# A change to a kernel

A Trainium2 kernel in Tile. Each change is traced through the code before it is run; then its result is given, and at the end why.

## The inputs

From the reference program:

~~~python
D_MODEL = 1024
BATCH = 1
SEQ = 512
DEPTH = 1
DEC_BATCH = 1
DEC_SEQ = 2048
PAST_LEN = 128
N_HEADS = 8
QK_NOPE = 64
QK_ROPE = 32
V_DIM = 64
Q_RANK = 256
KV_RANK = 128
ATTN_W = N_HEADS * V_DIM
Q_BLOCK = 128
ROPE_THETA = 10000.0
SSM_W = D_MODEL // 2
SSM_GROUP = 16
SSM_GROUPS = SSM_W // SSM_GROUP
SSM_STATE = 64
N_DIR = 2
DT_MIN = 1e-3
DT_MAX = 1e-1
IN_W = Q_RANK + KV_RANK + QK_ROPE + SSM_W
MIX_W = ATTN_W + SSM_W
D_FF = 4 * D_MODEL
EPS = 1e-6
kernel_name = "hymba_s5_mla_encoder"
_first_inputs = setup_inputs
_narrow_inputs = setup_inputs
~~~

The reference program's inputs, by name, type and shape:

~~~text
x_prompt: float32 [1, 512, 1024]
x_sample: float32 [1, 2048, 1024]
norm1_g: float32 [1, 1024]
w_in: float32 [1, 1024, 928]
q_norm_g: float32 [1, 256]
w_uq: float32 [1, 256, 768]
kv_norm_g: float32 [1, 128]
w_ukv: float32 [1, 128, 1024]
lam_re: float32 [1, 2, 32, 64]
lam_im: float32 [1, 2, 32, 64]
log_dt: float32 [1, 2, 32]
b_re: float32 [1, 2, 32, 64, 16]
b_im: float32 [1, 2, 32, 64, 16]
c_re: float32 [1, 2, 32, 16, 64]
c_im: float32 [1, 2, 32, 16, 64]
d_skip: float32 [1, 512]
w_glu: float32 [1, 512, 512]
b_glu: float32 [1, 512]
attn_out_g: float32 [1, 512]
ssm_out_g: float32 [1, 512]
w_out: float32 [1, 1024, 1024]
norm2_g: float32 [1, 1024]
w_mlp1: float32 [1, 1024, 4096]
w_mlp2: float32 [1, 4096, 1024]
final_g: float32 [1024]
~~~

## The kernel

This version passes the check below. Parts that the changes do not touch are left out, as marked.

~~~python
from contextlib import ExitStack
import numpy as np
import concourse.bass as bass
import concourse.tile as tile
from concourse import mybir
F32 = mybir.dt.float32
F32R = mybir.dt.float32r
AF = mybir.ActivationFunctionType
ALU = mybir.AluOpType
AX = mybir.AxisListType
PSUM = bass.MemoryType.PSUM
D = 1024
TP, TS = 512, 2048
T = TP + TS
NB = T // 512
H = 8
G = 32
EPS = 1e-6
SCALE = 1.0 / float(np.sqrt(96.0))
NJ = 322
FF = 4096
NG = 2
ENG = mybir.EngineType
ATT_COST = 1.2
MANUAL = (ENG.PE, ENG.Activation, ENG.DVE, ENG.Pool, ENG.SP)
def order(n):
    return np.arange(n).reshape(n // 8, 8).T.reshape(-1)
def result(gen):
    while True:
        try:
            next(gen)
        except StopIteration as e:
            return e.value
class Weights:
    DMA, HI, LO = 6, 3, 2
    def __init__(self, build, pool, raw_pool, srcs):
        self.build, self.pool, self.raw_pool, self.srcs = build, pool, raw_pool, srcs
        self.raw, self.tiles = {}, {}
        self.n = [0, 0, 0]
        self.used = 0
    def pump(self):
        b = self.build
        lim = [min(self.used + k + 1, len(self.srcs)) for k in (self.DMA, self.HI, self.LO)]
        for i in range(self.n[2], lim[2]):
            self.cast(i)
            wh, wl = self.tiles[i]
            b.lo(wl, self.raw.pop(i), wh, self.srcs[i][1])
            self.n[2] = i + 1
        for i in range(self.n[1], lim[1]):
            self.cast(i)
        for i in range(self.n[0], lim[0]):
            self.load(i)
    def cast(self, i):
        if i < self.n[1]:
            return
        self.load(i)
        wh = self.pool.tile([128, 4, 128], F32R, tag="wh", name="wh")
        wl = self.pool.tile([128, 4, 128], F32R, tag="wl", name="wl")
        self.build.hi(wh, self.raw[i])
        self.tiles[i] = (wh, wl)
        self.n[1] = i + 1
    def load(self, i):
        if i < self.n[0]:
            return
        raw = self.raw_pool.tile([128, 4, 128], F32, tag="wr", name="wr")
        self.build.dma(raw, self.srcs[i][0])
        self.raw[i] = raw
        self.n[0] = i + 1
    def take(self):
        self.pump()
        self.used += 1
        return self.tiles.pop(self.used - 1)
class Build:
    def __init__(self, tc, ins, outs):
        self.tc, self.nc, self.i, self.o = tc, tc.nc, ins, outs
    def dma(self, out, in_):
        self.nc.sync.dma_start(out=out, in_=in_)
    def hi(self, out, in_, **kw):
        self.nc.scalar.activation(out, in_, AF.Copy, **kw)
    def lo(self, out, in_, hi, eng=None):
        (eng or self.nc.vector).tensor_tensor(out, in_, hi.bitcast(F32), ALU.subtract)
    def mm3(self, ps, wh, wl, xh, xl, start=True, stop=True):
        mm = self.nc.tensor.matmul
        mm(ps, wh, xh, start=start, stop=False)
        mm(ps, wh, xl, start=False, stop=False)
        mm(ps, wl, xh, start=False, stop=stop)
    def pool(self, es, side, name, bufs, psum=False):
        kw = {"space": PSUM} if psum else {}
        return es.enter_context(self.tc.tile_pool(name=name, bufs=bufs, side=side, **kw))
    def constants(self, pool):
        nc = self.nc
        self.ones = pool.tile([128, 128], F32, name="ones")
        nc.vector.memset(self.ones, 1.0)
        self.ident = pool.tile([128, 128], F32, name="ident")
        self.dma(self.ident, self.i["ident"])
        self.mhalf = pool.tile([128, 1], F32, name="mhalf")
        nc.vector.memset(self.mhalf, -0.5)
        self.gains = pool.tile([128, 36], F32, name="gains")
        self.dma(self.gains, self.i["gains"])
        gn = self.gains
        self.g1, self.g2, self.gf = gn[:, 0:8], gn[:, 8:16], gn[:, 16:24]
        self.gm, self.gq, self.gkv = gn[:, 24:32], gn[:, 32:34], gn[:, 34:35]
    def rstd(self, sq, dim, ps_pool, sp, ptag):
        nc = self.nc
        n = sq.shape[-1] // 128
        st = ps_pool.tile([128, n], F32, tag=ptag, name="stat")
        for j in range(n):
            nc.tensor.matmul(st[:, j:j + 1], sq[:, 128 * j:128 * j + 128], self.ones[:, 0:1], start=True, stop=True)
        c = sp.tile([128, n], F32, tag="stcol", name="stcol")
        nc.vector.tensor_scalar(c, st, 1.0 / dim, EPS, ALU.mult, ALU.add)
        yield
        nc.gpsimd.tensor_tensor(c, c, self.mhalf[:, 0:1].to_broadcast([128, n]), ALU.pow)
        yield
        yield
        r = ps_pool.tile([128, 128 * n], F32, tag=ptag, name="rstd")
        for j in range(n):
            nc.tensor.matmul(r[:, 128 * j:128 * j + 128], c[:, j:j + 1].to_broadcast([128, 128]), self.ident,
                             start=True, stop=True)
        return r
    def load_w(self, pool, raw_pool, name, nk, cols, step):
        wh = pool.tile([128, nk, cols], F32R, name=name + "h")
        wl = pool.tile([128, nk, cols], F32R, name=name + "l")
        for k in range(0, nk, step):
            raw = raw_pool.tile([128, step, cols], F32, tag="wraw", name="wraw")
            self.dma(raw, self.i[name][:, k:k + step])
            self.hi(wh[:, k:k + step], raw)
            self.lo(wl[:, k:k + step], raw, wh[:, k:k + step])
        return wh, wl
    def split_x(self, x, xh, xl, k):
        self.hi(xh[:, k], x, scale=self.g1[:, k:k + 1])
        self.nc.vector.scalar_tensor_tensor(xl[:, k], x, self.g1[:, k:k + 1], xh[:, k].bitcast(F32),
                                            ALU.mult, ALU.subtract)
    def ssum(self, x, n, sp, tag):
        nc = self.nc
        w = x.shape[-1]
        sq = sp.tile([128, n, w], F32, tag=tag, name=tag)
        for k in range(n):
            nc.scalar.activation(sq[:, k], x[:, k], AF.Square)
        m = n
        while m > 1:
            m //= 2
            nc.gpsimd.tensor_tensor(sq[:, 0:m], sq[:, 0:m], sq[:, m:2 * m], ALU.add)
        return sq[:, 0]
    def project_in(self, es, name, tiles, nt, xbufs, hbufs, stats, cost):
        nc = self.nc
        S = "right"
        wp = self.pool(es, S, name + "w", 1)
        rp = self.pool(es, S, name + "r", 2)
        xr = self.pool(es, S, name + "x", xbufs)
        xp = self.pool(es, S, name + "h", hbufs)
        op = self.pool(es, S, name + "o", 3)
        pm = self.pool(es, S, name + "p", 3 if stats else 2, True)
        if stats:
            sp = self.pool(es, S, name + "s", 1)
            pst = self.pool(es, S, name + "q", 1, True)
        wh, wl = self.load_w(wp, rp, name, 8, tiles[-1][0] + tiles[-1][1], 1)
        yield 0.0
        for t0 in range(0, T, nt):
            b = t0 // 512
            o_ = slice(t0 % 512, t0 % 512 + nt)
            xh, xl = [], []
            if stats:
                x = xr.tile([128, 8, nt], F32, tag="x", name="x")
                for k in range(0, 8, 4):
                    self.dma(x[:, k:k + 4], self.i["xT"][:, k:k + 4, t0:t0 + nt])
                xs = [x[:, k] for k in range(8)]
            else:
                xs = []
                for k in range(0, 8, 2):
                    x = xr.tile([128, 2, nt], F32, tag="x", name="x")
                    self.dma(x, self.i["xT"][:, k:k + 2, t0:t0 + nt])
                    xs += [x[:, 0], x[:, 1]]
            for k in range(8):
                h_ = xp.tile([128, nt], F32R, tag="xh", name="xh")
                l_ = xp.tile([128, nt], F32R, tag="xl", name="xl")
                self.hi(h_, xs[k], scale=self.g1[:, k:k + 1])
                nc.vector.scalar_tensor_tensor(l_, xs[k], self.g1[:, k:k + 1], h_.bitcast(F32),
                                               ALU.mult, ALU.subtract)
                xh.append(h_)
# ... lines 180 to 183 left out
            for c0, mm, store in tiles:
                ps = pm.tile([128, nt], F32, tag="mm", name="mm")
# ... lines 186 to 188 left out
                o = op.tile([128, nt], F32, tag="o", name="o")
# ... lines 190 to 192 left out
    def store_u(self, m):
        def store(t0, o):
            if t0 < TP:
                d = self.uT[m][:, t0 // 64:(t0 + o.shape[1]) // 64, 0:64]
                j = 64
            else:
                d = self.uT[m][:, (t0 - TP) // 256:(t0 - TP + o.shape[1]) // 256, 64:320]
                j = 256
            self.dma(d, o.rearrange("p (t j) -> p t j", j=j))
        return store
    def store_c(self, m, mm):
        def store(t0, o):
            c = t0 % 512
            self.dma(self.cT[t0 // 512][m, 0:mm, c:c + o.shape[1]], o)
        return store
    def phase_qkv(self, es):
        tc, nc = self.tc, self.nc
        S = "right"
# ... lines 211 to 218 left out
        def norm_split(src, n, gains, dim, tag):
            c = sp.tile([128, n, 512], F32, tag="c" + tag, name="c" + tag)
            self.dma(c, src.rearrange("m p t -> p m t"))
            sq = self.ssum(c, n, sp, "sq")
            r = result(self.rstd(sq, dim, pm, sp, "mm"))
            ch = sp.tile([128, n, 512], F32R, tag="ch" + tag, name="ch" + tag)
            cl = sp.tile([128, n, 512], F32R, tag="cl" + tag, name="cl" + tag)
            for k in range(n):
                nc.vector.scalar_tensor_tensor(c[:, k], c[:, k], gains[:, k:k + 1], r, ALU.mult, ALU.mult)
                self.hi(ch[:, k], c[:, k])
                self.lo(cl[:, k], c[:, k], ch[:, k])
            return ch, cl
        def put(ps, store):
            o = op.tile([128, 2, 512], F32R, tag="qk", name="qk")
            self.hi(o[:, 0], ps)
            self.lo(o[:, 1], ps, o[:, 0])
            store(o.bitcast(F32))
        for b in range(NB):
            tok = slice(b * 512, (b + 1) * 512)
            cq_t = sp.tile([128, 512], F32, tag="cos", name="cos")
            sn_t = sp.tile([128, 512], F32, tag="sin", name="sin")
            sk_t = sp.tile([64, 512], F32, tag="sik", name="sik")
# ... lines 241 to 245 left out
            kr = sp.tile([64, 512], F32, tag="kr", name="kr")
            self.dma(kr, self.cT[b][3, 0:64])
            t1 = sp.tile([32, 512], F32, tag="t1", name="t1")
            t2 = sp.tile([32, 512], F32, tag="t2", name="t2")
# ... lines 250 to 252 left out
            ko = op.tile([32, 2, 512], F32R, tag="qk", name="kro")
# ... lines 254 to 257 left out
            for m in range(4):
                ps = pm.tile([128, 512], F32, tag="mm", name="mm")
                self.mm3(ps, kvh[:, 0, cols(m)], kvl[:, 0, cols(m)], ckh[:, 0], ckl[:, 0])
                def store(o, m=m):
                    self.dma(self.Ks[b][2 * m:2 * m + 2], o)
                put(ps, store)
                yield 1.2
            for t in range(4):
                ps = pm.tile([128, 512], F32, tag="mm", name="mm")
                tt = slice(t * 128, (t + 1) * 128)
                self.mm3(ps, ckh[:, 0, tt], ckl[:, 0, tt], kvh[:, 0, 512:], kvl[:, 0, 512:])
                vo = op.tile([128, 4, 4, 64], F32R, tag="qk", name="vo")
# ... lines 270 to 275 left out
            for m in (4, 5, 0, 1, 2, 3):
                ps = pm.tile([128, 512], F32, tag="mm", name="mm")
# ... lines 278 to 280 left out
                    def store(o, m=m):
                        self.dma(self.Qs[b][2 * m:2 * m + 2, 0:64], o)
                    put(ps, store)
                else:
                    c_ = sp.tile([128, 512], F32, tag=f"rc{m}", name=f"rc{m}")
                    s_ = sp.tile([128, 512], F32, tag=f"rs{m}", name=f"rs{m}")
# ... lines 287 to 294 left out
                            def store(o, r_=r_):
                                self.dma(self.Qs[b][:, 64 + 16 * r_:80 + 16 * r_], o)
                            put(c_, store)
                yield 2.0
    def cmul(self, outr, outi, ar, ai, br, bi, t, engs, conj=False):
        e1, e2 = engs
        t1, t2 = t
        e1.tensor_tensor(t1, ar, br, ALU.mult)
        e2.tensor_tensor(t2, ai, bi, ALU.mult)
        e1.tensor_tensor(outr, t1, t2, ALU.add if conj else ALU.subtract)
        e2.tensor_tensor(t1, ai, br, ALU.mult)
        e1.tensor_tensor(t2, ar, bi, ALU.mult)
        e2.tensor_tensor(outi, t1, t2, ALU.subtract if conj else ALU.add)
    def ssm_prep(self, kp, tp):
        nc = self.nc
        V, S = nc.vector, nc.scalar
        def t32(name, pool=tp, n=32):
            return pool.tile([128, n], F32, name=name)
        par = tp.tile([128, 3, 32], F32, name="par")
# ... lines 314 to 330 left out
        V.scalar_tensor_tensor(r, q, -c3, r, ALU.mult, ALU.add)
        V.tensor_scalar(r, r, 3.1415925, -3.1415925, ALU.min, ALU.max)
        sn, cs = t32("sn"), t32("cs")
        S.activation(sn, r, AF.Sin)
# ... lines 335 to 337 left out
        P = tp.tile([128, 2, 32, 9], F32, name="P")
        tm = tp.tile([128, 2, 32, 16], F32, name="tm")
# ... lines 340 to 351 left out
        e8 = tp.tile([128, 2, 32], F32, name="e8")
        ca, sa = cs, sn
        for s in range(3):
            t1 = t32("sqa")
            dst_c, dst_s = (e8[:, 0], e8[:, 1]) if s == 2 else (t32(f"c{s}"), t32(f"s{s}"))
            V.tensor_tensor(t1, sa, sa, ALU.mult)
            V.tensor_tensor(dst_c, ca, ca, ALU.mult)
# ... lines 359 to 361 left out
        self.r8 = kp.tile([128, 32], F32, name="r8")
# ... lines 363 to 365 left out
        self.pin = kp.tile([128, 2, 32, 8], F32, name="pin")
        pw = tp.tile([128, 2, 32, 8], F32, name="pw")
# ... lines 368 to 371 left out
        self.pout = kp.tile([128, 2, 32, 8], F32, name="pout")
# ... lines 373 to 382 left out
        bf = tp.tile([128, 2, 32], F32, name="bf")
# ... lines 384 to 386 left out
        B = tp.tile([128, 2, 32, 16], F32, name="B")
        self.dma(B, self.i["Bm"])
        self.bb = kp.tile([128, 2, 32, 16], F32, name="bb")
# ... lines 390 to 392 left out
        self.C = kp.tile([128, 2, 32, 16], F32, name="C")
        self.dma(self.C, self.i["Cm"])
        self.nCi = kp.tile([128, 32, 16], F32, name="nCi")
        V.tensor_scalar(self.nCi, self.C[:, 1], -1.0, None, ALU.mult)
        self.Cz = kp.tile([128, 2, 32, 2, 16], F32, name="Cz")
# ... lines 398 to 402 left out
        self.Dc = kp.tile([128, 32], F32, name="Dc")
        self.dma(self.Dc, self.i["Dm"])
        self.mask = kp.tile([128, NJ], F32, name="mask")
        self.dma(self.mask, self.i["mask"])
        self.Es = kp.tile([128, 2, 32, 32], F32, name="Es")
        self.Ek = kp.tile([128, 4, 3, 32], F32, name="Ek")
        E, te = self.Es, tp.tile([128, 2, 32, 16], F32, name="te")
        st_ = tp.tile([128, 2, 32], F32, name="step")
# ... lines 411 to 415 left out
        while w < 512:
            if w < 32:
                bc = lambda c: st_[:, c].unsqueeze(2).to_broadcast([128, 32, w])
                self.cmul(E[:, 0, :, w:2 * w], E[:, 1, :, w:2 * w], E[:, 0, :, 0:w], E[:, 1, :, 0:w],
                          bc(0), bc(1), (te[:, 0, :, 0:w], te[:, 1, :, 0:w]), (V, nc.gpsimd))
            else:
                n = {32: 0, 64: 1, 128: 2, 256: 3}[w]
                V.tensor_copy(self.Ek[:, n, 0:2], st_)
                V.tensor_scalar(self.Ek[:, n, 2], st_[:, 1], -1.0, None, ALU.mult)
            t1, nx = t32("sqe"), tp.tile([128, 2, 32], F32, tag="nx", name="nx")
# ... lines 426 to 432 left out
    def ssm(self, es):
        tc, nc = self.tc, self.nc
        V, S, GP = nc.vector, nc.scalar, nc.gpsimd
        L = "left"
# ... lines 437 to 442 left out
        NU = 2
        Ub = [bp.tile([128, NJ], F32, name=f"U{n}") for n in range(NU)]
# ... lines 445 to 447 left out
        def prep(gb):
            gs = slice(NG * gb, NG * gb + NG)
            shp = [128, NG, 8, 16]
            tm = bp.tile([128, 2, NG, 8, 16], F32, tag="tm", name="tm")
            bh = lambda x: x.unsqueeze(3).to_broadcast(shp)
            bt = lambda x: x.unsqueeze(2).to_broadcast(shp)
            M = bp.tile([128, 2, NG, 8, 16], F32, tag="M", name="M")
            self.cmul(M[:, 0], M[:, 1], bh(self.pin[:, 0, gs]), bh(self.pin[:, 1, gs]),
                      bt(self.bb[:, 0, gs]), bt(self.bb[:, 1, gs]), (tm[:, 0], tm[:, 1]), (GP, GP))
            O = bp.tile([128, 2, NG, 8, 16], F32, tag="O", name="O")
# ... lines 458 to 466 left out
            Oh = wp.tile([128, 2, NG, 128], F32R, tag="Oh", name="Oh")
            Ol = wp.tile([128, 2, NG, 128], F32R, tag="Ol", name="Ol")
# ... lines 469 to 471 left out
            dd = bp.tile([128, NG, 16], F32, tag="dd", name="dd")
            V.tensor_tensor(dd, self.ident[:, 0:16].unsqueeze(1).to_broadcast([128, NG, 16]),
                            self.Dc[:, gs].unsqueeze(2).to_broadcast([128, NG, 16]), ALU.mult)
            ws = bp.tile([128, NG, 2, 16], F32, tag="ws", name="ws")
            kw = ps_y.tile([128, NG, 2, 16], F32, tag="y", name="kw")
# ... lines 477 to 485 left out
            W = self.Wd[gb]
# ... lines 487 to 490 left out
            Tr = bp.tile([128, NG, 128], F32, tag="Tr", name="Tr")
# ... lines 492 to 495 left out
            Th = wp.tile([128, NG, 128], F32R, tag="Th", name="Th")
            Tl = wp.tile([128, NG, 128], F32R, tag="Tl", name="Tl")
            self.hi(Th, Tr)
            self.lo(Tl, Tr, Th, GP)
            Mh = wp.tile([128, 2, NG, 128], F32R, tag="Mh", name="Mh")
            Ml = wp.tile([128, 2, NG, 128], F32R, tag="Ml", name="Ml")
            tr = ps_y.tile([128, 2, NG, 128], F32, tag="y", name="tr")
# ... lines 503 to 508 left out
        def front(gg):
            U = Ub[gg % NU]
# ... lines 511 to 514 left out
            Uh = gp.tile([128, NJ], F32R, tag="Uh", name="Uh")
            Ul = gp.tile([128, NJ], F32R, tag="Ul", name="Ul")
            self.hi(Uh, U)
            self.lo(Ul, U, Uh, GP)
            E = gp.tile([128, 3, NJ], F32, tag="E", name="E")
            GP.tensor_copy(E[:, 0:2, 0:32], self.Es[:, :, gg])
            te = bp.tile([128, 2, 2, 128], F32, tag="te", name="te")
            for n, w in enumerate((32, 64, 128, 256)):
                k = min(w, NJ - w)
                er, ei, en = (self.Ek[:, n, c, gg:gg + 1] for c in range(3))
                S.activation(te[:, 1, 0, 0:k], E[:, 1, 0:k], AF.Copy, scale=en)
# ... lines 526 to 529 left out
            dec = ps_d.tile([128, NJ], F32, tag="dec", name="dec")
            S.activation(dec, self.mask, AF.Copy, scale=self.r8[:, gg:gg + 1])
            return Uh, Ul, E, dec
        def core(gg, ws, fr):
# ... lines 534 to 538 left out
            St = ps_s.tile([128, 2, 512], F32, tag="S", name="S")
# ... lines 540 to 542 left out
            r1 = gp.tile([128, 2, NJ], F32, tag="r1", name="r1")
# ... lines 544 to 552 left out
            for c in (1, 0):
                f_, e_ = slice(c * NJ, c * NJ + NJ), c * NJ + NJ
                back = slice(e_ - 1, c * NJ - 1 if c else None, -1)
                V.tensor_tensor_scan(Yf[64:128, back], dec[64:128, ::-1], rf[64:128, back], 0.0,
                                     ALU.mult, ALU.add)
            Yv = Yf[:, 1:2 * NJ + 1].rearrange("p (c j) -> p c j", c=2)
            x1 = gp.tile([128, 2, NJ], F32, tag="x1", name="x1", bufs=1)
# ... lines 560 to 562 left out
            Xh = gp.tile([128, 2, NJ], F32R, tag="Xh", name="Xh")
            Xl = gp.tile([128, 2, NJ], F32R, tag="Xl", name="Xl")
            self.hi(Xh, Yv)
            self.lo(Xl, Yv, Xh)
            yp = ps_y.tile([128, NJ], F32, tag="y", name="yp")
# ... lines 568 to 570 left out
            ge = gp.tile([128, NJ], F32, tag="ge", name="ge")
# ... lines 572 to 586 left out
    def glu(self, es):
        tc, nc = self.tc, self.nc
        L = "left"
# ... lines 590 to 595 left out
        bg = wp.tile([128, 2, 4], F32, name="bg")
        self.dma(bg[:, 0], self.i["b_glu"])
        nc.vector.tensor_scalar(bg[:, 1], bg[:, 0], 0.5, None, ALU.mult)
        for b in range(NB):
            g = gp.tile([128, 4, 512], F32, tag="g", name="g")
            for m in range(4):
                gv = g[:, m].rearrange("p (t j) -> p t j", j=(64 if b == 0 else 256))
                for t in range(8 if b == 0 else 2):
                    tt, cols = (t, slice(0, 64)) if b == 0 else (2 * b - 2 + t, slice(64, 320))
                    self.dma(gv[:, t], self.gT[m][:, 7 - tt, cols])
            gh = gp.tile([128, 4, 512], F32R, tag="gh", name="gh")
            gl = gp.tile([128, 4, 512], F32R, tag="gl", name="gl")
            self.hi(gh, g)
            self.lo(gl, g, gh)
            for m in range(4):
                c = slice(128 * m, 128 * m + 128)
                ps = pm.tile([128, 512], F32, tag="mm", name="mm")
                for k in range(4):
                    self.mm3(ps, wh[:, k, c], wl[:, k, c], gh[:, k], gl[:, k], k == 0, k == 3)
                th = op.tile([128, 512], F32, tag="th", name="th")
                nc.scalar.activation(th, ps, AF.Tanh, scale=0.5, bias=bg[:, 1, m:m + 1])
                nc.vector.tensor_scalar(th, th, 0.5, 0.5, ALU.mult, ALU.add)
                so = op.tile([128, 512], F32, tag="so", name="so")
# ... lines 619 to 621 left out
    def attention(self, es):
        tc, nc = self.tc, self.nc
        V, S, GP, PE = nc.vector, nc.scalar, nc.gpsimd, nc.tensor
        R = "right"
# ... lines 626 to 632 left out
        Vt = [cp.tile([128, 16, 3, 64], F32R, name=f"V{n}") for n in range(2)]
        Kt = [cp.tile([97, 2, TS], F32R, name=f"K{n}") for n in range(2)]
        onesel = cp.tile([128, 2, 128], F32, name="onesel")
        for e in range(2):
            V.memset(onesel[:, e, 64 * (1 - e):64 * (1 - e) + 64], 1.0)
            V.memset(onesel[:, e, 64 * e:64 * e + 64], 0.0)
            V.tensor_copy(Vt[e][:, :, 0 if e else 2], self.ones[:, 0:64].unsqueeze(1).to_broadcast([128, 16, 64]))
            V.tensor_copy(Kt[e][96:97, 0], self.ones[96:97, 0:1].to_broadcast([1, TS]))
        prompt = [[(2 * p + e, 0, 512 * p, 4) for e in range(2)] for p in range(H // 2)]
        sample = [[(h, b, 0, 16) for b in qb] for qb in ((1, 2), (3, 4)) for h in range(H)]
        def load_k(h, kb, c0):
            c = slice(c0, c0 + 512)
            self.dma(Kt[h % 2][0:64, :, c].bitcast(F32), self.Ks[kb][h])
            self.dma(Kt[h % 2][64:96, :, c].bitcast(F32), self.Kr[kb])
        def load_v(h, kb, c0):
            e = h % 2
            self.dma(Vt[e][:, c0 // 128:c0 // 128 + 4, e:e + 2].bitcast(F32),
                     self.Vs[kb][:, :, h].rearrange("t p d -> p t d"))
        def load_q(job):
            q = qp.tile([97, 2, 1024], F32R, tag="q", name="q")
            for i, (h, b, _, _) in enumerate(job):
                self.dma(q[0:96, :, i * 512:i * 512 + 512].bitcast(F32), self.Qs[b][h])
            return q
        def load(job):
            h = job[0][0]
            load_k(h, 1, 0)
            q = load_q(job)
            for i in range(1, 4):
                load_k(h, 1 + i, 512 * i)
            return q
        def load_vs(job):
            for i in range(4):
                load_v(job[0][0], 1 + i, 512 * i)
        def maxpass(job, q):
            mx = ep.tile([128, 8, 4], F32, tag="mx", name="mx")
            nc_ = job[0][3] // 4
            for i in range(8):
                h, _, c0, _ = job[i // 4]
                for c in range(nc_):
                    ps = ps_m.tile([128, 512], F32, tag="m", name="m")
# ... lines 673 to 676 left out
            if nc_ > 1:
                m1 = ep.tile([128, 8], F32, tag="m1", name="m1")
                V.tensor_reduce(m1, mx, AX.X, ALU.max)
            else:
                m1 = mx[:, :, 0]
            yield
            ps = ps_m.tile([128, 512], F32, tag="m", name="mt")
            PE.transpose(ps[0:8, 0:128], m1, self.ident)
            nm = ep.tile([8, 128], F32R, tag="nm", name="nm")
# ... lines 686 to 689 left out
            def __init__(self, key, q, i):
                self.h, self.b, self.c0, self.n = key
                self.e, self.q, self.qs = self.h % 2, q, slice(512 * i, 512 * i + 512)
                self.prev = self.acc = self.A = None
        late, ready = [], []
        st = {"n": 0, "open": None, "fin": None, "free": -1, "done": 0}
        def tick(a=None, i=0):
            st["n"] += 1
            n = st["n"]
            if a is not None:
                k, q = Kt[a.e], a.q
                ks = slice(a.c0 + i * 128, a.c0 + (i + 1) * 128)
                ps = ps_s.tile([128, 512], F32, tag="s", name="s")
                PE.matmul(ps, k[0:96, 1, ks], q[0:96, 0, a.qs], start=True, stop=False)
                PE.matmul(ps, k[0:96, 0, ks], q[0:96, 1, a.qs], start=False, stop=False)
                PE.matmul(ps, k[0:97, 0, ks], q[0:97, 0, a.qs], start=False, stop=True)
                ph = pp.tile([128, 512], F32R, tag="ph", name="ph")
                pl = pp.tile([128, 512], F32R, tag="pl", name="pl")
                S.activation(ps, ps, AF.Exp, scale=SCALE)
                self.hi(ph, ps)
            yield
            if st["fin"] is not None:
                finish(st["fin"])
                st["fin"], st["open"], st["free"] = None, None, n
            for _ in range(2):
                if not ready or ready[0][0] >= n:
                    break
                _, o, j, h_, l_ = ready[0]
                if st["open"] is not o:
                    if st["open"] is not None or st["free"] >= n:
                        break
                    st["open"] = o
                    o.A = ps_a.tile([128, 512], F32, tag="A", name="A")
                    o.B = ps_a.tile([128, 512], F32, tag="B", name="B")
                ready.pop(0)
                v, t = Vt[o.e], o.c0 // 128 + j
                vb = v[:, t, 0:2] if o.e else v[:, t, 1:3]
                PE.matmul(o.A, v[:, t, o.e:o.e + 2].rearrange("p a d -> p (a d)"), h_,
                          start=(j == 0), stop=(j == o.n - 1))
                PE.matmul(o.B, vb.rearrange("p a d -> p (a d)"), l_, start=(j == 0), stop=False)
                if j == o.n - 1:
                    st["fin"] = o
                    break
            while late:
                o, j, ps_, h_, l_ = late.pop(0)
                self.lo(l_, ps_, h_)
                if j == 0:
                    o.prev = h_
                elif j == 1:
                    o.acc = ep.tile([128, 512], F32, tag="acc", name="acc", bufs=2)
                    GP.tensor_tensor(o.acc, o.prev.bitcast(F32), h_.bitcast(F32), ALU.add)
                else:
                    GP.tensor_tensor(o.acc, o.acc, h_.bitcast(F32), ALU.add)
                ready.append((n, o, j, h_, l_))
            if a is not None:
                late.append((a, i, ps, ph, pl))
        def finish(a):
            e = a.e
            PE.matmul(a.B, onesel[:, e], a.acc, start=False, stop=True)
            o_ = slice(64 * e, 64 * e + 64)
            x_ = slice(64 * (1 - e), 64 * (1 - e) + 64)
            al = ep.tile([128, 512], F32, tag="al", name="al")
            bt = ep.tile([128, 512], F32, tag="bt", name="bt")
            S.activation(al[o_], a.A[x_], AF.Copy)
            S.activation(bt, a.B, AF.Copy)
            V.tensor_tensor(al[o_], a.A[o_], al[o_], ALU.add)
            GP.tensor_tensor(al[o_], bt[o_], al[o_], ALU.add)
            self.dma(self.aT[a.b][64 * e:64 * e + 64, a.h // 2], al[o_])
            self.dma(self.sums[a.b][a.h:a.h + 1], bt[64 * (1 - e):64 * (1 - e) + 1])
            st["done"] += 1
            if st["done"] in (H, 3 * H, 5 * H):
                self.flags.add(f"att{st['done'] // (2 * H)}")
        def flush():
            while late or ready or st["fin"] is not None:
                result(tick())
                yield 0.6
        def run(job, q, nx, nq, late_v, begin):
            n, done = 2 * job[0][3], 0
            mp = maxpass(nx, nq) if nx else None
            n_max = 2 + 2 * nx[0][3] if nx else 0
            halves = [Half(key, q, i) for i, key in enumerate(job)]
            for s in range(n):
                if s == 6 and late_v:
                    load_vs(nx)
                t = tick(halves[s // job[0][3]], s % job[0][3])
                for x in (0.5, 1):
                    next(t, None)
                    while mp and done * (n - 2 - begin) < n_max * (s + x - begin):
                        next(mp, None)
                        done += 1
                    yield ATT_COST / 2
            for _ in mp or ():
                pass
        for h in range(H):
            load_k(h, 0, 512 * (h // 2))
        qs = {0: load_q(prompt[0])}
        for h in range(H):
            load_v(h, 0, 512 * (h // 2))
        jobs = prompt + sample
        np_ = len(prompt)
        result(maxpass(jobs[0], qs[0]))
        for j, job in enumerate(jobs):
            if j == np_:
                yield from flush()
                qs[j] = load(job)
                load_vs(job)
                result(maxpass(job, qs[j]))
                yield "manual"
            nx = jobs[j + 1] if j + 1 not in (np_, len(jobs)) else None
            if nx:
                qs[j + 1] = load(nx) if j >= np_ else load_q(nx)
            yield from run(job, qs.pop(j), nx, qs.get(j + 1), nx and j >= np_, 5 if j >= np_ else 0)
        yield from flush()
    def split(self, dst_h, dst_l, src, eng=None):
        self.hi(dst_h, src)
        self.lo(dst_l, src, dst_h, eng)
    def norm(self, xs, dim, pp):
        acc = self.mt.tile([128, 512], F32, tag="acc", name="acc", bufs=1)
        for k, x in enumerate(xs):
            self.add_square(acc, x, k)
            yield
        yield
        return (yield from self.rstd(acc, dim, pp, self.mt, "p"))
    def add_square(self, acc, x, k):
        if k == 0:
            self.nc.scalar.activation(acc, x, AF.Square)
            return
        t = self.mt.tile([128, 512], F32, tag="sq", name="sq", bufs=2)
        self.nc.scalar.activation(t, x, AF.Square)
        self.nc.gpsimd.tensor_tensor(acc, acc, t, ALU.add)
    def mlp_pre(self, b, hx, pp, wo):
        nc = self.nc
        V, S, GP = nc.vector, nc.scalar, nc.gpsimd
        tok = slice(b * 512, (b + 1) * 512)
        x = hx.tile([128, 8, 512], F32, tag="xa", name="xa")
        h = hx.tile([128, 8, 512], F32R, tag="h", name="h")
        l = hx.tile([128, 8, 512], F32R, tag="l", name="l")
        self.dma(x[:, 4:8], self.sT[b])
        cs = self.mt.tile([128, 8, 4], F32, tag="cs", name="cs", bufs=1)
        self.dma(cs, self.sums[b].rearrange("h (p c) -> p h c", c=4))
        self.dma(x[:, 0:4], self.aT[b])
        yield
        yield
        yield
        V.reciprocal(cs, cs)
        dr = self.tc.dram_tile([8, 512], F32, name=f"rsum{b}")
        self.dma(dr.rearrange("h (p c) -> p h c", c=4), cs)
        wo.pump()
        def scale(ks, r):
            prev = None
            for k in ks:
                V.scalar_tensor_tensor(x[:, k], x[:, k], self.gm[:, k:k + 1], r, ALU.mult, ALU.mult)
                self.hi(h[:, k], x[:, k])
                if prev is not None:
                    self.lo(l[:, prev], x[:, prev], h[:, prev])
                prev = k
                yield
            self.lo(l[:, prev], x[:, prev], h[:, prev])
        def rows():
            for k in range(4):
                rr = self.mt.tile([128, 512], F32, tag="rr", name="rr", bufs=2)
                for e in range(2):
                    self.dma(rr[64 * e:64 * e + 64], dr[2 * k + e:2 * k + e + 1].to_broadcast([64, 512]))
                yield rr
        rs = rows()
        r = yield from self.norm([x[:, k] for k in range(4, 8)], 512, pp)
        rr = [next(rs), next(rs)]
        yield from scale(range(4, 8), r)
        for k in range(4):
            GP.tensor_tensor(x[:, k], x[:, k], rr[k], ALU.mult)
            nx = next(rs, None)
            if nx is not None:
                rr.append(nx)
            yield
        r = yield from self.norm([x[:, k] for k in range(4)], 512, pp)
        yield from scale(range(4), r)
        for k in range(0, 8, 2):
            self.dma(x[:, k:k + 2], self.i["xT"][:, k:k + 2, tok])
        acc = self.mt.tile([128, 512], F32, tag="acc", name="acc", bufs=1)
        for m in range(8):
            ps = pp.tile([128, 512], F32, tag="p", name="ps")
            for k0 in (4, 0):
                wh, wl = wo.take()
                for k in range(4):
                    self.mm3(ps, wh[:, k], wl[:, k], h[:, k0 + k], l[:, k0 + k],
                             k0 == 4 and k == 0, k0 == 0 and k == 3)
                    if k % 2:
                        yield
            V.tensor_tensor(x[:, m], ps, x[:, m], ALU.add)
            self.add_square(acc, x[:, m], m)
        yield
        yield
        r = yield from self.rstd(acc, D, pp, self.mt, "p")
        h = hx.tile([128, 8, 512], F32R, tag="h", name="h")
        l = hx.tile([128, 8, 512], F32R, tag="l", name="l")
        prev = None
        for k in range(8):
            t = self.mt.tile([128, 512], F32, tag="sq", name="t", bufs=2)
            V.scalar_tensor_tensor(t, x[:, k], self.g2[:, k:k + 1], r, ALU.mult, ALU.mult)
            self.hi(h[:, k], t)
            self.lo(l[:, k], t, h[:, k])
            yield
        self.streams[b] = (h, l, x)
    def mlp(self, b, side):
        nc = self.nc
        V, S, GP = nc.vector, nc.scalar, nc.gpsimd
        hs, ls, xa = self.streams[b]
        later = []
        todo = None
        def step():
            nonlocal todo
            due = later[:]
            later.clear()
            for f in due:
                f()
            if todo is None:
                todo = side()
            if todo is not None:
                next(todo, None)
        def hidden():
            ps = self.mp.tile([128, 512], F32, tag="p", name="ps")
            for k0 in (0, 4):
                wh, wl = self.ws.take()
                for k in range(4):
                    self.mm3(ps, wh[:, k], wl[:, k], hs[:, k0 + k], ls[:, k0 + k],
                             k0 == 0 and k == 0, k0 == 4 and k == 3)
                    if k % 2 and k0 + k < 7:
                        step()
                    yield 0.64
            t = self.mt.tile([128, 512], F32, tag="t", name="t", bufs=2)
            S.activation(t, ps, AF.Relu)
            S.activation(t, t, AF.Square)
            zh = self.mz.tile([128, 512], F32R, tag="zh", name="zh")
            zl = self.mz.tile([128, 512], F32R, tag="zl", name="zl")
            self.hi(zh, t)
            later.append(lambda: self.lo(zl, t, zh))
            step()
            return zh, zl
        def project(zs, final):
            for m0 in (0, 4):
                ws = [self.ws.take() for _ in range(2)]
                for m in range(4):
                    ps = self.mp.tile([128, 512], F32, tag="p", name="ps")
                    for j, ((wh, wl), (zh, zl)) in enumerate(zip(ws, zs)):
                        self.mm3(ps, wh[:, m], wl[:, m], zh, zl, j == 0, j == 1)
                        yield 0.64
                    V.tensor_tensor(xa[:, m0 + m], ps, xa[:, m0 + m], ALU.add)
                    if final is not None:
                        self.add_square(final, xa[:, m0 + m], m0 + m)
                    step()
        zs = []
        nf = FF // 128
        for f in range(nf):
            z = yield from hidden()
            zs.append(z)
            if f % 2 == 0 and f:
                yield from project(zs[f - 2:f], None)
        while todo is not None and next(todo, todo) is not todo:
            yield 1.28
        acc = self.mt.tile([128, 512], F32, tag="acc", name="acc", bufs=1)
        yield from project(zs[nf - 2:nf], acc)
        self.sq = acc
    def mlp_tail(self, b, pp):
        xa = self.streams[b][2]
        yield
        r = yield from self.rstd(self.sq, D, pp, self.mt, "p")
        yield
        for k in range(8):
            self.nc.vector.scalar_tensor_tensor(xa[:, k], xa[:, k], self.gf[:, k:k + 1], r, ALU.mult, ALU.mult)
            if k % 2:
                self.dma(self.o["yT"][:, k - 1:k + 1, b * 512:(b + 1) * 512], xa[:, k - 1:k + 1])
            yield
    def w_list(self, kind):
        P, V = self.nc.gpsimd, self.nc.vector
        if kind == "out":
            return [(self.i["w_out"][m][:, k:k + 4], V) for m in range(8) for k in (4, 0)]
        out = []
        nf = FF // 128
        for f in range(nf):
            out += [(self.i["w1"][f][:, k:k + 4], P) for k in (0, 4)]
            if f % 2 == 0 and f or f == nf - 1:
                f0 = f - 1 if f == nf - 1 else f - 2
                out += [(self.i["w2"][f0 + j][:, k:k + 4], V) for k in (0, 4) for j in range(2)]
        return out
    def mlps(self):
        yield "manual"
        self.streams = {}
        with ExitStack() as es, ExitStack() as es_r:
            L = "left"
            self.mt = self.pool(es, L, "mt", 1)
            self.mz = self.pool(es, L, "mz", 3)
            mw = self.pool(es, L, "mw", 6)
            mr = self.pool(es, L, "mr", 5)
            mp = self.mp = self.pool(es, L, "mp", 2, True)
            hl = self.pool(es, L, "hl", 1)
            lists = [self.w_list(k) for k in ("out", "mlp", "out", "mlp", "mlp", "mlp", "mlp")]
            self.ws = Weights(self, mw, mr, [w for l in lists for w in l])
            hr = wo = None
            def costed(gen):
                for _ in gen:
                    yield 1.28
            def sides(b):
                nonlocal hr, wo
                if hr is None:
                    if "attend" not in self.flags or b != 1:
                        return None
                    hr = self.pool(es_r, "right", "hr", 1)
                    wp = self.pool(es_r, "right", "wo", 5)
                    rp = self.pool(es_r, "right", "wor", 5)
                    self.mp = self.pool(es_r, "right", "mpr", 6, True)
                    wo = Weights(self, wp, rp, self.w_list("out") * 3)
                def gen():
                    if b > 1:
                        yield from self.mlp_tail(b - 1, mp)
                        yield from (None for _ in range(40))
                    if b + 1 < NB:
                        yield from self.mlp_pre(b + 1, hr if b % 2 else hl, mp, wo)
                return gen()
            for b in range(NB):
                if b < 2:
                    yield f"att{b}"
                    yield from costed(self.mlp_pre(b, hl, mp, self.ws))
                elif b not in self.streams:
                    yield "attend"
                    yield from costed(sides(b - 1))
                yield from self.mlp(b, lambda b=b: sides(b))
                if b == 0 or b == NB - 1:
                    yield from costed(self.mlp_tail(b, mp))
    def scratch(self):
        tc = self.tc
        d = tc.dram_tile
        self.uT = [d([128, 8, 320], F32, name=f"uT{m}") for m in range(4)]
        self.gT = [d([128, 8, 320], F32, name=f"gT{m}") for m in range(4)]
        self.Ks = [d([H, 64, 2, 512], F32, name=f"Ks{b}") for b in range(NB)]
        self.Qs = [d([H, 96, 2, 512], F32, name=f"Qs{b}") for b in range(NB)]
        self.Kr = [d([32, 2, 512], F32, name=f"Kr{b}") for b in range(NB)]
        self.Vs = [d([4, 128, 8, 128], F32, name=f"Vs{b}") for b in range(NB)]
        self.Wd = [d([NG, 16, 15, 16], F32, name=f"Wd{g}") for g in range(G // NG)]
        self.cT = [d([4, 128, 512], F32, name=f"cT{b}") for b in range(NB)]
        self.aT = [d([128, 4, 512], F32, name=f"aT{b}") for b in range(NB)]
        self.sT = [d([128, 4, 512], F32, name=f"sT{b}") for b in range(NB)]
        self.sums = [d([8, 512], F32, name=f"sum{b}") for b in range(NB)]
    def left(self, upto):
        with ExitStack() as keep:
            kp = self.pool(keep, "left", "sk", 1)
            self.rs1 = kp.tile([128, NB, 512], F32, name="rs1")
            with ExitStack() as es:
                yield from self.ssm_prep(kp, self.pool(es, "left", "st", 1))
            yield "u01"
            with ExitStack() as es:
                yield from self.ssm(es)
            yield "proj"
        self.flags.add("ssm")
        with ExitStack() as es:
            yield from self.glu(es)
        if upto < 4:
            return
        yield from self.mlps()
    def right(self, upto):
        u = [self.store_u(m) for m in range(4)]
        c = [self.store_c(m, mm) for m, mm in enumerate((128, 128, 128, 64))]
        with ExitStack() as es:
            yield from self.project_in(es, "w_u", [(0, 128, u[0]), (128, 128, u[1])], 512, 2, 10, True, 5.2)
        self.flags.add("u01")
        with ExitStack() as es:
            tiles = [(0, 128, u[2]), (128, 128, u[3]), (256, 128, c[0]), (384, 128, c[1]),
                     (512, 128, c[2]), (640, 64, c[3])]
            yield from self.project_in(es, "w_r", tiles, 256, 3, 12, False, 5.2)
        self.flags |= {"u23", "proj"}
        with ExitStack() as es:
            yield from self.phase_qkv(es)
        if upto < 3:
            return
        yield "ssm"
        with ExitStack() as es:
            yield from self.attention(es)
        self.flags.add("attend")
    def run(self, upto=99):
        self.scratch()
        self.flags = set()
        with ExitStack() as root:
            self.constants(self.pool(root, "left", "const", 1))
            threads = [self.left(upto), self.right(upto)]
            state = drive([[0.0, i, g, None] for i, g in enumerate(threads)], self.flags)
            if state:
                self.flags.add("manual")
                with self.tc.manual_schedule(engines=set(MANUAL)):
                    drive(state, self.flags)
def drive(state, flags):
    while state:
        ready = [s for s in state if s[3] is None or s[3] in flags]
        if not ready:
            break
        s = min(ready, key=lambda s: s[:2])
        if s[3] is not None:
            s[0] = max(s[0], max(o[0] for o in state))
            s[3] = None
            continue
        try:
            r = next(s[2])
        except StopIteration:
            state.remove(s)
            continue
        if isinstance(r, str):
            s[3] = r
        else:
            s[0] += r or 0.0
    return state
def layouts(inputs):
    f = {k: np.asarray(v) for k, v in inputs.items()}
    A = np.ascontiguousarray
    xs = [f["x_prompt"][0][order(TP)], f["x_sample"][0][order(TS)]]
    x = np.concatenate(xs, 0)
    d = {}
    d["xT"] = A(x.T.reshape(8, 128, T).transpose(1, 0, 2))
    w = f["w_in"][0].reshape(8, 128, 928).transpose(1, 0, 2)
    d["w_u"] = A(w[:, :, 416:672])
    kr = w[:, :, 384:416]
# ... lines 1108 to 1121 left out
    d["cosT"] = A(np.tile(cos, (8, 1)))
    d["sinT"] = A(np.tile(sin, (8, 1)))
# ... lines 1124 to 1140 left out
    d["w_out"] = A(f["w_out"][0].reshape(8, 128, 8, 128).transpose(2, 1, 0, 3))
    d["w1"] = A(f["w_mlp1"][0].reshape(8, 128, 32, 128).transpose(2, 1, 0, 3))
    d["w2"] = A(f["w_mlp2"][0].reshape(32, 128, 8, 128))
    return d
def finish(yT):
    y = np.asarray(yT).transpose(1, 0, 2).reshape(D, T).T
    outs = []
    for y_, n in ((y[:TP], TP), (y[TP:], TS)):
        o = np.empty((1, n, D), np.float32)
        o[0, order(n)] = y_
        outs.append(o)
    return tuple(outs)
def kernel(**inputs):
    import concourse.bacc as bacc
    from concourse.bass_utils import run_bass_kernel_spmd
    nc = bacc.Bacc("TRN2", target_bir_lowering=False, num_devices=1)
    arrays = layouts(inputs)
    ins = {k: nc.dram_tensor(k, v.shape, mybir.dt.from_np(v.dtype), kind="ExternalInput").ap()
           for k, v in arrays.items()}
    outs = {"yT": nc.dram_tensor("yT", (128, 8, T), F32, kind="ExternalOutput").ap()}
    with tile.TileContext(nc, schedule_with_timeline_sim=True) as tc:
        Build(tc, ins, outs).run()
    r = run_bass_kernel_spmd(nc, [arrays], core_ids=[0])
    return finish(r.results[0]["yT"])
~~~

## The check

Each version is built for the chip and then run in the instruction-level simulator with its race detector on. The run must end, and the outputs must be finite and agree with the reference within bounds. A version can fail by a data race, a semaphore race, a deadlock, NaN or inf, wrong values, a read of memory that it has not written, or a refusal by the build. The simulator fills memory that was never written with NaN and refuses most reads of bytes that still belong to an earlier tile. Tile gives a tile its slot at its first write; tiles of one tag take their slots in the order in which the code first writes them, while other ready work may be reordered; a deadlock over slots is found when the kernel is built.

## Change 1, to the kernel above

~~~diff
--- before.py
+++ after.py
@@ -38,6 +38,9 @@
         self.raw, self.tiles = {}, {}
         self.n = [0, 0, 0]
         self.used = 0
+    def prefetch(self):
+        for i in range(self.n[0], min(self.used + self.DMA, len(self.srcs))):
+            self.load(i)
     def pump(self):
         b = self.build
         lim = [min(self.used + k + 1, len(self.srcs)) for k in (self.DMA, self.HI, self.LO)]
@@ -828,6 +831,7 @@
         cs = self.mt.tile([128, 8, 4], F32, tag="cs", name="cs", bufs=1)
         self.dma(cs, self.sums[b].rearrange("h (p c) -> p h c", c=4))
         self.dma(x[:, 0:4], self.aT[b])
+        wo.prefetch()
         yield
         yield
         yield
@@ -922,8 +926,8 @@
             zh = self.mz.tile([128, 512], F32R, tag="zh", name="zh")
             zl = self.mz.tile([128, 512], F32R, tag="zl", name="zl")
             self.hi(zh, t)
+            step()
             later.append(lambda: self.lo(zl, t, zh))
-            step()
             return zh, zl
         def project(zs, final):
             for m0 in (0, 4):
@@ -947,6 +951,7 @@
         while todo is not None and next(todo, todo) is not todo:
             yield 1.28
         acc = self.mt.tile([128, 512], F32, tag="acc", name="acc", bufs=1)
+        step()
         yield from project(zs[nf - 2:nf], acc)
         self.sq = acc
     def mlp_tail(self, b, pp):
@@ -966,7 +971,7 @@
         out = []
         nf = FF // 128
         for f in range(nf):
-            out += [(self.i["w1"][f][:, k:k + 4], P) for k in (0, 4)]
+            out += [(self.i["w1"][f][:, k:k + 4], V if f == 0 else P) for k in (0, 4)]
             if f % 2 == 0 and f or f == nf - 1:
                 f0 = f - 1 if f == nf - 1 else f - 2
                 out += [(self.i["w2"][f0 + j][:, k:k + 4], V) for k in (0, 4) for j in range(2)]
~~~

### Trace

1. The hunks in order:
 - `Weights.prefetch` loads raw tiles (tag "wr") up to `used + 6`.
 - `mlp_pre` calls `wo.prefetch()` after its three loads on the SP queue, before three yields.
 - `hidden` runs `step()` before `later.append(...)`, which moves the `lo` into `zl`.
 - `mlp` adds a `step()` before the last `project`.
 - `w_list` gives the two w1 entries of f = 0 to DVE instead of Pool.

2. When does `prefetch` load anything? `pump` at used = u leaves n[0] = u+7, and `take` then makes used = u+1. A later prefetch has the limit used+6 = u+7 = n[0], so it loads nothing. It acts only on a fresh object: `self.ws` at b = 0, and `wo` in the first side of b = 1. There n = [0,0,0], so it loads tiles 0 to 5. That is six tiles in pools "mr" or "wor", both with 5 buffers.

3. Tile 5 therefore waits for the slot of tile 0, whose readers are `hi` and `lo` of index 0, written later in `wo.pump()`. In the old `pump` the loads of 5 and 6 came after `lo(0)`. The scheduling of `mlps` is manual, so the SP queue stops at this load. Is there a cycle? One needs `hi(0)` or `lo(0)` to sit behind work that needs a DMA queued after the load of raw 5.

4. Case b = 0. Both threads enter manual at the same cost c, and left goes first by index.
 - Left emits x, cs, aT and the six loads, then stands at c+1.28.
 - Right emits `load(nx)` behind raw 5, then half ticks of 0.6. Left's empty resumes come at 1.28 and 2.56.
 - Left resumes at 3.84, when right has run seven half ticks, s = 0 to 3.
 - The current job reads Kt, Vt and q loaded before `yield "manual"`. The new K and q are first read by `maxpass`. With `begin` = 5 and done = 0, `n_max * (s + x - 5)` is first positive at s = 5, x = 0.5. `load_vs(nx)` is at s = 6.
 - `V.reciprocal(cs, cs)` needs the cs load, which precedes the prefetch. The `dr` store sits behind raw 5, but its first readers, the `rr` loads, come after `pump`.
 Hence `hi(0)` and `lo(0)` need only earlier DMAs. Raw 5 gets its slot and the queue moves on.

5. Case `wo`, inside `mlp(1)`. From the prefetch to the pump there are three steps. A hidden has 4 steps and 2 takes; a project has 8 steps and takes two weights at each `m0`. Any three consecutive steps span at most 2 takes, for example from a hidden's last step into `project`. The loads of those takes queue behind raw 5. Their casts are indices used+3 and used+4, and n[0] was already used+6, so their data is issued earlier. ACT and DVE reach `wo`'s `hi(0)` and `lo(0)` without any blocked DMA. The attention that would share the queue has ended, because `sides` needs "attend".

6. In that `pump`, `cast(0)` calls `load(0)`, which returns since 0 < n[0] = 6. `self.raw.pop(0)` finds its tile. After three `lo`s and one more `hi`, only load 6 is left, and it needs raw 1's slot, freed by `lo(1)` just above. The names and bytes agree.

7. The moved `step()`. Formerly the `lo` was run at once; now it stays in `later`. Is `zl` read before it is written?
 - f = 0: z0's `lo` runs at hidden 1, k = 1.
 - f = 2: z1's runs in hidden 2, then `project(zs[0:2])` reads z0 and z1. z2's runs after m = 0 of that project.
 - f = 30: project reads 28 and 29; z30's runs inside it.
 - f = 31: no project in the loop, so z31 is still pending. The new `step()` runs it before `project(zs[30:32])`.
 Every read follows its write in code order, so Tile orders it. Each lambda holds its own call's `zl, t, zh`.

8. Slots. Tag "t" has 2 buffers: t[f] is read before t[f+1] is first written at the end of the next hidden. Tag "zl" has 3: during project(f-2, f-1) the live ones are f-2, f-1 and f. z[f+1] is written only after that project, after f-2 is finished with. No first write waits for a later reader.

9. Could the new `step()` start a side generator and abandon it? If `todo` is None, no yield lies between hidden 31's own step and this one, so the flags, and `side()`'s answer, are the same. If it is exhausted, `next(todo, None)` does nothing.

10. DVE for f = 0: `lo` is `tensor_tensor` with SBUF operands all starting at partition 0, as the w2 entries already are. The Trainium skill's quadrant rule for two SBUF inputs is met.

11. Weighing. The riskiest access is the sixth prefetched raw load with five buffers, which makes SP wait for a later `lo(0)`. It is closed by cs and raw 0 being issued earlier and by `maxpass` starting only at s = 5. What remains is whether manual scheduling lets the other engines run on past a waiting SP. A pass is expected.

Verdict before the run: it passes the check (chance of passing: 75 in 100).

### Result

The version passed the check.

## Why change 1 passed

A near version read memory that it had not written, or went out of bounds:

~~~text
RuntimeError: Attempt to read data for sbuf tensor zl_17436 (id: 2647) accessed memory that's potentially conflicting with
  - zl_16636 (line 927, 
~~~

From that version to this one:

~~~diff
--- before.py
+++ after.py
@@ -952,4 +952,5 @@
             yield 1.28
         acc = self.mt.tile([128, 512], F32, tag="acc", name="acc", bufs=1)
+        step()
         yield from project(zs[nf - 2:nf], acc)
         self.sq = acc
@@ -971,5 +972,5 @@
         nf = FF // 128
         for f in range(nf):
-            out += [(self.i["w1"][f][:, k:k + 4], P) for k in (0, 4)]
+            out += [(self.i["w1"][f][:, k:k + 4], V if f == 0 else P) for k in (0, 4)]
             if f % 2 == 0 and f or f == nf - 1:
                 f0 = f - 1 if f == nf - 1 else f - 2
~~~

The change could most easily have broken at the last hidden block. `hidden` now calls `step()` before `later.append(lambda: self.lo(zl, t, zh))`, so each `zl` stays unwritten until some later step. For f = 0 to 30 a step comes before the read: one in the next hidden, or one in an earlier `project`. For f = 31 no hidden follows, and `yield from project(zs[nf - 2:nf], acc)` reads `zl` in its first m, at j = 1, before that m's own `step()`. The added `step()` in front of that call empties `later`, so `lo` writes the tile first.

The near version has the reordered append but not this `step()`. Its message refuses a read of a `zl` tile whose bytes conflict with another `zl` tile. The message names no f; the block is likely f = 31, because there alone the printed code reads before `lo`. Tag "zl" has 3 buffers, so the bytes would be those of an earlier `zl`. The deciding rule comes from the text of the check and the message: Tile gives a slot at the first write, and a read placed before it finds another tile's bytes.

The other differing hunk only chooses the engine of the two f = 0 `lo` writes in each of the five "mlp" lists.

On a chip. No chip run of this version is shown, and a pass in the simulator leaves that open.

The trace in hindsight. The forecast was right. Step 7 decided it: it found z31 pending and named the new `step()` as the line that writes it.

Step 5 is false in "Any three consecutive steps span at most 2 takes". From a hidden's second step before a `project`, three steps span 3 takes: the k0 = 4 take, then two at `m0`. The third would cast index used+5, still below the issued used+6, so its conclusion survives.

Step 4's "Both threads enter manual at the same cost c" is a guess: `drive` lifts a woken thread to the current maximum, so if left was the cheaper, or the two were level, right starts at c+1.28 and has run 5 half ticks, not 7. The conclusion holds either way.

The pass settles step 11's doubt about a waiting SP queue.

To carry over. When a deferred write is queued after the step that used to flush it, find the last item of the loop and check that some flush still comes before its first read.
